# A change to a kernel

A Trainium2 kernel in raw Bass. Each change is traced through the code before it is run; then its result is given, and at the end why.

## The inputs

From the reference program:

~~~python
D_MODEL = 1024
BATCH = 1
SEQ = 1024
DEPTH = 1
DEC_BATCH = 8
DEC_SEQ = 4
PAST_LEN = 2048
PAGE_SIZE = 128
HEAD_DIM = 64
N_HEADS = 8
N_KV_HEADS = 2
GROUP = N_HEADS // N_KV_HEADS
ATTN_WIDTH = N_HEADS * HEAD_DIM
KV_WIDTH = N_KV_HEADS * HEAD_DIM
CMP_BLOCK = 64
CMP_HIDDEN = 128
SEL_BLOCK = CMP_BLOCK
N_SEL = 16
WINDOW = 512
WIN_QBLOCK = 128
SEL_QBLOCK = 64
ROT_DIM = HEAD_DIM // 4
ROPE_THETA = 500000.0
RNN_WIDTH = D_MODEL - ATTN_WIDTH
RNN_BLOCKS = 8
RNN_BLOCK_W = RNN_WIDTH // RNN_BLOCKS
CONV_W = 4
LRU_C = 8.0
D_FF = ((8 * D_MODEL + 3 * 256 - 1) // (3 * 256)) * 256
IN_COLS = 2 * RNN_WIDTH + ATTN_WIDTH + 6 * KV_WIDTH + 3 * N_HEADS
ATTN_SCALE = HEAD_DIM ** -0.5
EPS = 1e-6
NEG_INF = -1e30
FORCE_SCORE = 1e4
kernel_name = 'hymba_rglru_nsa_adaln_step'
~~~

## The kernel

This version passes the check below. Parts that the changes do not touch are left out, as marked.

~~~python
import math
from contextlib import ExitStack
import numpy as np
import concourse.bass as bass
from concourse import mybir
F32 = mybir.dt.float32
I32 = mybir.dt.int32
ALU = mybir.AluOpType
ACT = mybir.ActivationFunctionType
AX = mybir.AxisListType.X
ds = bass.ds
P = 128
D_MODEL = 1024
SEQ = 1024
DEC_BATCH = 8
# ... lines 16 to 19 left out
HEAD_DIM = 64
# ... lines 21 to 25 left out
BLOCK = 64
# ... lines 27 to 30 left out
HALF = ROT_DIM // 2
ROPE_THETA = 500000.0
RNN_WIDTH = D_MODEL - ATTN_WIDTH
# ... lines 34 to 40 left out
KD = D_MODEL // P
RS = DEC_BATCH * DEC_SEQ
ROWS = SEQ + RS
TILES = SEQ // P
NG = 3
GR = ROWS // NG
KR = RNN_WIDTH // P
KA = ATTN_WIDTH // P
KF = D_FF // P
COND = 1 + DEC_BATCH
KV_COLS = 6 * KV_WIDTH
NAT_COLS = KV_COLS + 3 * N_HEADS
Q_COL = 2 * RNN_WIDTH
# ... lines 54 to 56 left out
SG = DEC_BATCH // 4
# ... lines 58 to 61 left out
L_CHUNK = 8
N_LCH = BLOCK // L_CHUNK
# ... lines 64 to 74 left out
class Steps:
    def __init__(self, eng, sem):
        self.eng, self.sem, self.base, self.n = eng, sem, 0, 0
    def done(self, ins):
        ins.then_inc(self.sem, 1)
        self.n += 1
    def fence(self):
        self.eng.wait_ge(self.sem, self.base + self.n)
    def then(self, ins):
        self.done(ins)
        self.fence()
# ... lines 86 to 91 left out
def bcast(ap, axis, n):
    v = ap.unsqueeze(axis)
    shape = list(v.shape)
    shape[axis] = n
    return v.to_broadcast(shape)
def constants():
# ... lines 98 to 104 left out
    ct, st = np.ones((P, ROWS), f), np.zeros((P, ROWS), f)
# ... lines 106 to 114 left out
    nat = np.zeros((P, 2, TILES + 1, HALF), f)
    for t in range(TILES + 1):
        n = min(P, ROWS - t * P)
        nat[:n, 0, t], nat[:n, 1, t] = cos[t * P:t * P + n], sin[t * P:t * P + n]
    c["rope_nat"] = nat.reshape(P, -1)
# ... lines 120 to 128 left out
    m = np.zeros((P, SG, RS), f)
    for g in range(SG):
# ... lines 131 to 138 left out
    c["row_in_block"] = (np.arange(P)[:, None] % 2 * N_LCH + np.arange(N_LCH)[None, :]).astype(np.int32)
    c["part_in_page"] = (np.arange(P)[:, None] % 8 + np.zeros((1, DEC_BATCH), int)).astype(np.int32)
    return c
class Ctx:
    def __init__(self, nc, stack, dram):
        self.nc, self.stack, self.dram, self.made = nc, stack, dram, []
        self.psum = stack.enter_context(nc.psum_tensor("banks", [P, 8 * 512], F32))
        self.ps = [self.psum[:, j * 512:(j + 1) * 512] for j in range(8)]
    def sems(self, names):
        made = [self.nc.alloc_semaphore(name=n) for n in names.split()]
        self.made += made
        return made
    def recycle(self):
        self.nc.clear_and_free_semaphores(self.made)
        self.made = []
        self.nc.all_engine_barrier()
# ... lines 155 to 176 stand in the diff
        x_nat = sb(nc, st, "x_nat", [P, TILES + 1, D_MODEL])
        vec_nat = sb(nc, st, "vec_nat", [P, P])
        c_nat = sb(nc, st, "c_nat", [COND, D_MODEL])
        c_act = sb(nc, st, "c_act", [COND, D_MODEL])
        s_nat = sb(nc, st, "s_nat", [4 * DEC_BATCH, RNN_WIDTH])
# ... lines 182 to 187 stand in the diff
        @block.sync
        def _(sp):
            sp.dma_start(ident[:, :], d["ident"]).then_inc(ident_loaded, 16)
            sp.dma_start(c_nat[0:1, :], d["c_prompt"]).then_inc(cond_loaded, 16)
            sp.dma_start(c_nat[1:COND, :], d["c_sample"]).then_inc(cond_loaded, 16)
# ... lines 193 to 197 left out
            for q in range(EARLY // WC):
                sp.dma_start(w[q], w_view[:, :, q * WC * P:(q + 1) * WC * P]).then_inc(w_loaded[q], 16)
        @block.gpsimd
        def _(pool):
            pool.memset(ones[:, :], 1.0).then_inc(consts_set, 1)
            pool.memset(eps[:, :], EPS).then_inc(consts_set, 1)
            for name, (a, b) in VEC.items():
                src = d[name]
                while len(src.shape) > 1:
                    src = src.rearrange("a b -> (a b)") if len(src.shape) == 2 else src.rearrange("a b c -> (a b c)")
                pool.dma_start(vec_nat[a:b, :], src.rearrange("(r n) -> r n", n=P)).then_inc(vec_loaded, 16)
# ... lines 209 to 223 stand in the diff
        @block.tensor
        def _(pe):
            pe.wait_ge(ident_loaded, 16)
            pe.wait_ge(cond_ready, 1)
            for c in range(KD):
                t = pe.transpose(ps[5][:, c * COND:(c + 1) * COND], c_act[:, c * P:(c + 1) * P], ident[0:COND, 0:COND])
            t.then_inc(small_turned, 1)
            for t in range(TILES + 1):
                n = min(P, ROWS - t * P)
                pe.wait_ge(x_loaded[min(t // 4, 2)], 16)
                for h in range(2):
                    step = 2 * t + h
                    if step >= 4:
                        pe.wait_ge(x_copied_a if h else x_copied_v, (step - 4) // 2 + 1)
                    for c in range(4):
# ... lines 239 to 256 stand in the diff
                n = min(P, ROWS - t * P)
                act.wait_ge(x_turned, 2 * t + 2)
                act.activation(xT[:, 4:8, t * P:t * P + n],
                               ps[(2 * t + 1) % 4][:, :].rearrange("p (c n) -> p c n", c=4)[:, :, 0:n],
                               ACT.Copy).then_inc(x_copied_a, 1)
        @block.vector
        def _(dve):
            dve.wait_ge(small_turned, 1)
            dve.tensor_copy(cT[:, :, :], ps[5][:, 0:KD * COND].rearrange("p (c n) -> p c n", c=KD)).then_inc(small_copied, 1)
            for t in range(TILES + 1):
                n = min(P, ROWS - t * P)
                dve.wait_ge(x_turned, 2 * t + 1)
# ... lines 269 to 274 stand in the diff
            dve.tensor_copy(state[:, :, :], ps[6][:, 0:KR * 32].rearrange("p (c n) -> p c n", c=KR)).then_inc(small_copied, 1)
            dve.wait_ge(small_copied, 3)
            dve.wait_ge(pages_loaded, 16 * (SG + DEC_BATCH + 2))
            for g in range(SG):
                dve.scalar_tensor_tensor(page_rows[:, g, :], table[:, g:g + 1].to_broadcast([P, N_LCH]), 2 * N_LCH,
                                         iota[:, 0:N_LCH], ALU.mult, ALU.add).then_inc(pages_ready, 1)
# ... lines 281 to 287 stand in the diff
    nc, ps = k.nc, k.ps
    g_of, factors, shifts, ones, eps = adaln
    sq_ready, sq_used0, sq_used1, summed, root_ready, stepped, scaled, done_a = k.sems(
        " ".join(f"{tag}_{n}" for n in "sq_ready sq_used0 sq_used1 summed root_ready stepped scaled done_a".split()))
    sq_used = [sq_used0, sq_used1]
    NPART = len(parts)
    with ExitStack() as st:
        sq = [sb(nc, st, f"{tag}_sq{p}", [P, ROWS]) for p in range(2)]
        rstd = [sb(nc, st, f"{tag}_rstd{n}", [P, ROWS]) for n in range(NPART)]
        gain = sb(nc, st, f"{tag}_gain", [P, KD, COND])
        block = st.enter_context(nc.Block())
        @block.scalar
        def _(act):
# ... lines 301 to 307 left out
            for j, chunks in enumerate(parts):
                act.wait_ge(summed, j + 1)
                for g in range(NG):
                    r = act.activation(rstd[j][:, g * GR:(g + 1) * GR], ps[NG * j + g][:, 0:GR], ACT.Sqrt,
                                       bias=eps[:, 0:1], scale=1.0 / (P * len(chunks)))
                r.then_inc(root_ready, 1)
            if shifts is not None:
                for n, c in enumerate(c for chunks in parts for c in chunks):
                    act.wait_ge(scaled, n + 1)
                    act.activation(outs(c)[:, 0:SEQ], outs(c)[:, 0:SEQ], ACT.Identity, bias=shifts(c)[:, 0:1],
                                   scale=gain[:, c, 0:1]).then_inc(done_a, 1)
                act.wait_ge(done_a, KD)
        @block.tensor
        def _(pe):
            n = 0
            for j, chunks in enumerate(parts):
# ... lines 324 to 331 left out
                pe.sem_inc(summed, 1)
        @block.vector
        def _(dve):
            s = Steps(dve, stepped)
            if shifts is not None:
                s.done(dve.scalar_tensor_tensor(gain[:, :, :], factors, 1.0, bcast(g_of, 2, COND), ALU.add, ALU.mult))
            n = 0
            for j, chunks in enumerate(parts):
                dve.wait_ge(root_ready, j + 1)
                s.then(dve.reciprocal(rstd[j][:, :], rstd[j][:, :]))
                for c in chunks:
                    if shifts is None:
# ... lines 344 to 348 left out
            if shifts is not None:
                for n, c in enumerate(c for chunks in parts for c in chunks):
                    rows = outs(c)[:, SEQ:ROWS].rearrange("p (b s) -> p b s", b=DEC_BATCH)
                    dve.wait_ge(scaled, n + 1)
                    s.then(dve.tensor_tensor(rows, rows, bcast(gain[:, c, 1:COND], 2, DEC_SEQ), ALU.mult))
                    s.then(dve.tensor_tensor(rows, rows, bcast(shifts(c)[:, 1:COND], 2, DEC_SEQ), ALU.add))
            dve.wait_ge(scaled, sum(map(len, parts)))
def copy_chunk(dst):
    def take(dve, s, i, p, banks, tmp):
        for g in range(NG):
            r = dve.tensor_copy(dst[:, ds(i * 2 + p, 1), g * GR:(g + 1) * GR], banks[g].unsqueeze(1))
            if g < NG - 1:
                s.done(r)
        return r
    take.per = 2 * (NG - 1)
# ... lines 364 to 378 stand in the diff
        wa = sb(nc, st, "wa", [P, 2, KR, P])
# ... lines 380 to 386 stand in the diff
        last = sb(nc, st, "last", [P, KR, LAST])
        last_nat = i4[0:LAST, 0, 0:RNN_WIDTH]
        block = st.enter_context(nc.Block())
        @block.sync
        def _(sp):
            sp.wait_ge(cleared, 1)
            for j, w in enumerate(("lru_wa", "lru_wx")):
                for h in range(2):
# ... lines 395 to 404 stand in the diff
            sp.dma_start(d["new_conv_prompt"][0, 0], last_nat[0:3, :]).then_inc(stored, 16)
            sp.dma_start(d["new_conv_sample"][0].rearrange("b w n -> (b w) n"), last_nat[3:3 + n, :]).then_inc(stored, 16)
            sp.dma_start(d["new_lru_h_prompt"][0], last_nat[3 + n:4 + n, :]).then_inc(stored, 16)
            sp.dma_start(d["new_lru_h_sample"][0], last_nat[4 + n:LAST, :]).then_inc(stored, 16)
            sp.wait_ge(stored, 64)
        @block.gpsimd
        def _(pool):
# ... lines 412 to 424 stand in the diff
                if c:
                    pe.wait_ge(act_done, 2 * c)
                for j in range(2):
                    for g in range(NG):
# ... lines 429 to 437 stand in the diff
            m.then_inc(last_turned, 1)
# ... lines 439 to 444 stand in the diff
                    for g in range(NG):
# ... lines 446 to 451 stand in the diff
            act.wait_ge(decay_ready, 1)
            for c in range(KR):
# ... lines 454 to 467 stand in the diff
            s.done(dve.tensor_copy(xs[:, :, :, 0:3], state[:, :, 0:3 * DEC_BATCH].rearrange("p c (b w) -> p c b w", w=3)))
            s.then(dve.tensor_copy(xs[:, :, :, 3:], z_in[:, :, SEQ:ROWS].rearrange("p c (b s) -> p c b s", s=DEC_SEQ)))
            s.done(dve.tensor_copy(last[:, :, 0:3], z_in[:, :, SEQ - 3:SEQ]))
            s.done(dve.tensor_copy(last[:, :, 3:3 + 3 * DEC_BATCH].rearrange("p c (b w) -> p c b w", w=3), xs[:, :, :, DEC_SEQ:]))
            for c in range(KR):
                x, o = z_in[:, c, :], conv[:, c, :]
                so = o[:, SEQ:ROWS].rearrange("p (b s) -> p b s", s=DEC_SEQ)
                w = [V["conv_w"][:, j * KR + c:j * KR + c + 1] for j in range(CONV_W)]
                b = V["conv_b"][:, c:c + 1]
                s.done(dve.tensor_scalar(o[:, 0:SEQ], x[:, 0:SEQ], w[3], b, ALU.mult, ALU.add))
                s.then(dve.tensor_scalar(so, xs[:, c, :, 3:3 + DEC_SEQ], w[3], b, ALU.mult, ALU.add))
                for j in (2, 1, 0):
                    lag = 3 - j
                    s.done(dve.scalar_tensor_tensor(o[:, lag:SEQ], x[:, 0:SEQ - lag], w[j], o[:, lag:SEQ], ALU.mult, ALU.add))
                    r = dve.scalar_tensor_tensor(so, xs[:, c, :, j:j + DEC_SEQ], w[j], so, ALU.mult, ALU.add)
# ... lines 483 to 487 left out
            dve.wait_ge(rates_ready, 1)
            s.then(dve.tensor_scalar(t[:, 3, :], t[:, 1, :], 2.0, None, ALU.add))
            s.then(dve.reciprocal(t[:, 3, :], t[:, 3, :]))
            s.then(dve.tensor_tensor(t[:, 1, :], t[:, 1, :], t[:, 3, :], ALU.mult))
            s.then(dve.tensor_tensor(t[:, 3, :], t[:, 1, :], t[:, 1, :], ALU.mult))
            s.then(dve.tensor_scalar(t[:, 4, :], t[:, 3, :], 1.0 / 17, 1.0 / 15, ALU.mult, ALU.add))
            for n in (13, 11, 9, 7, 5, 3, 1):
                s.then(dve.tensor_tensor(t[:, 4, :], t[:, 4, :], t[:, 3, :], ALU.mult))
                s.then(dve.tensor_scalar(t[:, 4, :], t[:, 4, :], 1.0 / n, None, ALU.add))
            s.then(dve.scalar_tensor_tensor(t[:, 4, :], t[:, 4, :], 2.0, t[:, 1, :], ALU.mult, ALU.mult))
            s.then(dve.scalar_tensor_tensor(t[:, 5, :], t[:, 2, :], 0.0, t[:, 4, :], ALU.max, ALU.add))
            s.then(dve.tensor_scalar(t[:, 6, :], t[:, 5, :], -LRU_C, None, ALU.mult))
            dve.tensor_scalar(t[:, 7, :], t[:, 5, :], LRU_C, None, ALU.mult).then_inc(decay_ready, 1)
# ... lines 501 to 509 stand in the diff
                first_b = r4[:, c, SEQ:ROWS:DEC_SEQ]
                first_a = a4[:, c, SEQ:ROWS:DEC_SEQ]
                s.then(dve.tensor_tensor(t[:, 0:2, :].rearrange("p a b -> p (a b)"), first_a, state[:, c, 3 * DEC_BATCH:], ALU.mult))
                s.then(dve.tensor_tensor(first_b, first_b, t[:, 0:2, :].rearrange("p a b -> p (a b)"), ALU.add))
                s.then(dve.memset(first_a, 0.0))
                s.then(dve.tensor_tensor_scan(conv[:, c, :], a4[:, c, :], r4[:, c, :], 0.0, ALU.mult, ALU.add))
                s.done(dve.tensor_copy(last[:, c, 27:28], conv[:, c, SEQ - 1:SEQ]))
                s.done(dve.tensor_copy(last[:, c, 28:36], conv[:, c, SEQ + DEC_SEQ - 1:ROWS:DEC_SEQ]))
            s.fence()
            dve.sem_inc(last_ready, 1)
# ... lines 520 to 527 stand in the diff
            dve.tensor_copy(last_nat, ps[6][0:LAST, :]).then_inc(last_copied, 1)
def keys_and_values(k, hT, qT, qR, kvn, kT, gates, q_plain, q_rot, k_new, v_new, gate_rows, ident, kv_stored):
    nc, ps, d = k.nc, k.ps, k.dram
    (w_loaded, tabs_loaded, rot_summed, turned_taken, nat_summed, nat_v, nat_a, stepped, keys_ready, gates_ready,
     scratch_stored, gates_loaded, staged_clear, queries_rotated) = k.sems(
# ... lines 533 to 536 left out
    with ExitStack() as st:
# ... lines 538 to 548 left out
        def _(sp):
# ... lines 550 to 553 left out
            sp.dma_start(w[:, :, :], d["w_in"][0, :, NAT_COL:NAT_COL + NAT_COLS].rearrange("(k p) n -> p k n", p=P)
                         ).then_inc(w_loaded, 16)
            sp.wait_ge(nat_v, T9)
            sp.wait_ge(nat_a, T9)
            flat = {n: d[n].rearrange("x b s c h d -> (x b s) (c h d)") for n in
                    ("new_cmp_prompt", "new_cmp_sample", "new_sel_prompt", "new_sel_sample", "new_win_prompt")}
            W2 = 2 * KV_WIDTH
            sp.dma_start(flat["new_cmp_prompt"].rearrange("(t p) n -> p t n", p=P), kvn[:, 0:TILES, 0:W2]).then_inc(kv_stored, 16)
            sp.dma_start(flat["new_cmp_sample"], kvn[0:RS, TILES, 0:W2]).then_inc(kv_stored, 16)
            sp.wait_ge(keys_ready, 1)
            sp.dma_start(flat["new_sel_prompt"].rearrange("(t p) n -> p t n", p=P), kvn[:, 0:TILES, W2:2 * W2]).then_inc(kv_stored, 16)
            sp.dma_start(flat["new_sel_sample"], kvn[0:RS, TILES, W2:2 * W2]).then_inc(kv_stored, 16)
            sp.dma_start(flat["new_win_prompt"].rearrange("(t p) n -> p t n", p=P),
# ... lines 567 to 570 left out
            sp.wait_ge(kv_stored, 16 * (5 + DEC_BATCH))
        @block.tensor
        def _(pe):
# ... lines 574 to 582 left out
            pe.wait_ge(w_loaded, 16)
# ... lines 584 to 605 left out
        def _(act):
            for t in range(T9):
                n = rows_of(t)
                act.wait_ge(nat_summed, t + 1)
                bank = ps[2 * (t % 2) + 1]
# ... lines 611 to 619 left out
                act.activation(kvn[0:n, t, HN:KV_COLS], bank[0:n, 0:KV_COLS - HN], ACT.Copy).then_inc(nat_a, 1)
# ... lines 621 to 632 left out
            act.wait_ge(gates_loaded, 16 * SG * BT * N_KV)
        @block.vector
        def _(dve):
# ... lines 636 to 654 left out
            dve.sem_inc(queries_rotated, 1)
# ... lines 656 to 684 left out
            dve.sem_inc(keys_ready, 1)
# ... lines 686 to 696 left out
def compress(k, ck_s, cv_s, ck_p, cv_p, ident, page_rows, space):
    nc, ps, d = k.nc, k.ps, k.dram
    (w1_loaded0, w1_loaded1, rows_loaded00, rows_loaded01, rows_loaded10, rows_loaded11, p_loaded0, p_loaded1, multiplied,
     turned, copied_v, copied_a, zero_set, all_summed, bias_ready, hid_ready, w2_loaded, w2_clear, out_summed,
     out_taken) = k.sems(
# ... lines 702 to 709 left out
    STEPS = (SG + 1) * LP
# ... lines 711 to 715 left out
    with ExitStack() as st:
# ... lines 717 to 738 left out
        def _(sp):
# ... lines 740 to 745 left out
            with sp.Fori(0, TRIPS) as i:
                for p in range(2):
                    sp.wait_ge(multiplied, i * (2 * STEPS) + (p - 1) * STEPS + AHEAD)
                    for c in range(2):
                        sp.dma_start(w1[p][:, c, :, :], w1_view[:, c, ds(i * (2 * LP) + p * LP, LP), :]).then_inc(w1_loaded[p], 16)
                    sp.dma_start(prows[p][0:NBP, :], prompt_rows[:, ds(i * (2 * ROWF) + p * ROWF, ROWF)]).then_inc(p_loaded[p], 16)
                    for h in range(N_KV):
                        sp.dma_start(prows[p][NBP:NPB, :].rearrange("p (l c h d) -> p l c h d", c=2, h=N_KV, d=HEAD_DIM)[:, :, :, h],
                                     pe_enc[ds(i * (2 * L_CHUNK) + p * L_CHUNK, L_CHUNK)].unsqueeze(0)).then_inc(p_loaded[p], 16)
# ... lines 755 to 767 left out
        def _(pe):
# ... lines 769 to 771 left out
            pe.sem_inc(multiplied, AHEAD)
            with pe.Fori(0, TRIPS) as i:
                for p in range(2):
                    def turn(v):
                        at = p * STEPS + v
                        src, n = source(v, p)
                        if v == 0:
                            pe.wait_ge(w1_loaded[p], i * 32 + 32)
                            pe.wait_ge(rows_loaded[0][p], i * 16 + 16)
                        if v == LP:
                            pe.wait_ge(rows_loaded[1][p], i * 16 + 16)
                        for e in range(2):
                            for c in range(2):
                                m = pe.transpose(ps[4 + 2 * (at % 2) + e][:, c * n:(c + 1) * n], src[:, e, c, :], ident[0:n, 0:n])
                        m.then_inc(turned, 1)
                    def multiply(v):
                        at = p * STEPS + v
# ... lines 789 to 792 left out
                        pe.wait_ge(copied_v, i * (4 * STEPS) + 2 * at + 2)
                        pe.wait_ge(copied_a, i * (4 * STEPS) + 2 * at + 2)
# ... lines 795 to 826 left out
        def copy_turn(eng, copy, copied, e, i, p, v):
            at = p * STEPS + v
            n = counts[turn_of(v)[0]]
            eng.wait_ge(turned, i * (2 * STEPS) + at + 1)
            eng.wait_ge(multiplied, i * (2 * STEPS) + at - 1 + AHEAD)
# ... lines 832 to 848 left out
        def _(dve):
# ... lines 850 to 858 left out
            dve.tensor_copy(ck_s[:, :], ps[6][:, 0:SG * P]).then_inc(out_taken, 1)
            dve.tensor_copy(ck_p[:, :], ps[6][:, SG * P:SG * P + NBP]).then_inc(out_taken, 1)
# ... lines 861 to 866 left out
def prompt_attention(k, qT, qR, kvn, kT, gates, ck_p, cv_p, attn, ident):
    nc, ps, psum, d = k.nc, k.ps, k.psum, k.dram
    (masks_loaded, masks_cast, v_clear, v_spread, staged, scored, max_ready, probs_ready, turned0, turned1, copied0, copied1,
     out_summed, merged, stepped, cmp_scored, cmp_shifted, cmp_exp, cmp_probs, cmp_turned, cmp_copied, cmp_summed,
     cmp_merged, merged_half) = k.sems(" ".join("s6_" + n for n in (
# ... lines 872 to 881 left out
    with ExitStack() as st:
# ... lines 883 to 896 left out
        cT = pT[1][:, SEQ - 2 * P:SEQ].rearrange("p (a n) -> p a n", a=2)
# ... lines 898 to 911 left out
        def _(pe):
            pe.wait_ge(masks_cast, 3)
            pe.wait_ge(v_spread, 16 * HT * N_KV)
            with pe.Fori(0, KA) as i:
# ... lines 916 to 935 left out
                def turn(u):
                    pe.wait_ge(probs_ready, i * U + u + 1)
                    n = len(tiles_of[u])
                    if u >= 1:
                        pe.wait_ge(copied0, i * U + u)
                    for j in range(min(n, 4)):
                        m = pe.transpose(ps[4][:, j * P:(j + 1) * P], probs[u % 2][:, j * P:(j + 1) * P], ident[:, :])
                    m.then_inc(turned0, 1)
                    if second[u]:
                        if upto[u] >= 2:
                            pe.wait_ge(copied1, i * C1 + upto[u] - 1)
                        for j in range(4, n):
                            m = pe.transpose(ps[5][:, (j - 4) * P:(j - 3) * P], probs[u % 2][:, j * P:(j + 1) * P], ident[:, :])
                        m.then_inc(turned1, 1)
# ... lines 950 to 972 left out
                flat = cs[:, :, :, :].rearrange("p t h n -> p (t h n)")
# ... lines 974 to 988 left out
        def _(act):
            with act.Fori(0, KA) as i:
# ... lines 991 to 1001 left out
                def copy(u):
# ... lines 1003 to 1006 left out
                    act.activation(pT[u % 2][:, 0:n], ps[4][:, 0:n], ACT.Copy).then_inc(copied0, 1)
# ... lines 1008 to 1015 left out
        def _(dve):
# ... lines 1017 to 1026 left out
            with dve.Fori(0, KA) as i:
# ... lines 1028 to 1079 left out
                dve.tensor_copy(cT[:, :, :], ps[7][:, 0:2 * P].rearrange("p (a n) -> p a n", a=2)).then_inc(cmp_copied, 1)
# ... lines 1081 to 1097 left out
def sample_attention(k, q_plain, q_rot, k_new, v_new, gate_rows, ck_s, cv_s, page_parts, attn, ident, space, win_space,
                     score_space):
    nc, ps, d = k.nc, k.ps, k.dram
    (masks_loaded, kv_loaded, win_loaded, consts_set, misc_summed, misc_taken, k_turned, k_copied_v, k_copied_a, k_used,
     chunk_taken, exp_ready, exp_done, cmp_norm, probs_scaled, p_turned, p_copied_v, p_copied_a, p_used, opened, out_done,
     out_taken, out_stored, out_back, stepped) = k.sems(" ".join("s7_" + n for n in (
# ... lines 1104 to 1106 left out
    NS, NW = PAST_LEN + RS, WINDOW + RS
    CH = 5
    UN = CH * BT
    TURNS = [("cmp", 0, 0, False), ("win", 0, 4, False), ("win", 4, 1, True)] + [
# ... lines 1111 to 1114 left out
    with ExitStack() as st:
# ... lines 1116 to 1125 left out
        at = NS + NW + 2 * 4 * P
        mask_win = score_space[:, at:at + WP * P]
        square = NCAND * NCAND
        earlier = space[:, 0:square].rearrange("p (a b) -> p a b", a=NCAND)
# ... lines 1130 to 1143 left out
        def _(sp):
# ... lines 1145 to 1163 left out
            sp.wait_ge(out_back, 16 * SG * BT * N_KV)
        @block.gpsimd
        def _(pool):
# ... lines 1167 to 1174 left out
            pool.wait_ge(kv_loaded, 16 * DEC_BATCH)
        @block.tensor
        def _(pe):
            pe.wait_ge(consts_set, 1)
            pe.wait_ge(masks_loaded, 64)
            for g in range(SG):
# ... lines 1181 to 1205 left out
                def score(w):
                    c, b = unit(w)
                    n = g * UN + w
                    at = g * CH + c
                    copied(pe, k_copied_v, k_copied_a, n, 0)
                    if b == 0 and at >= 2:
                        pe.wait_ge(chunk_taken, at - 1)
                    pe.matmul(ps[at % 2][:, :], lhsT=q_rot[:, g * BT + b, :], rhs=kTs[n % 4][:, :], start=(b == 0),
                              stop=(b == BT - 1)).then_inc(k_used, 1)
                def turn_p(j):
                    br, tile, count, new = TURNS[j]
# ... lines 1217 to 1228 left out
                def pv(j):
                    br, tile, count, new = TURNS[j]
# ... lines 1231 to 1278 left out
        def copy_k(eng, copy, count, g, w):
# ... lines 1280 to 1283 left out
            copy(kTs[n % 4][:, :], ps[2 + n % 2]).then_inc(count, 1)
        def copy_p(eng, copy, count, g, j):
# ... lines 1286 to 1290 left out
            if br == "cmp" or new:
                copy(pT[n % 2][0:RS, 0, :], ps[4 + n % 2][0:RS, 0:P]).then_inc(count, 1)
            else:
                copy(pT[n % 2][:, :, :], ps[4 + n % 2].rearrange("p (a n) -> p a n", a=4)).then_inc(count, 1)
# ... lines 1295 to 1314 left out
        def _(dve):
            s = Steps(dve, stepped)
            dve.wait_ge(masks_loaded, 64)
            for g in range(SG):
# ... lines 1319 to 1334 left out
                def take_chunk(c):
                    at = g * CH + c
                    dve.wait_ge(k_used, g * UN + BT * (c + 1))
                    bank = ps[at % 2]
                    if c == 0:
                        dve.tensor_tensor(win[:, 0:WINDOW], bank, mask_win[:, :], ALU.add).then_inc(chunk_taken, 1)
                    else:
                        lay = "p (t k r) -> p t k r"
                        dve.tensor_tensor(sel[:, (c - 1) * 512:c * 512].rearrange(lay, t=4, r=4), bank.rearrange(lay, t=4, r=4),
                                          bcast(bcast(unselected[:, :], 1, 4), 3, 4), ALU.add).then_inc(chunk_taken, 1)
# ... lines 1345 to 1382 left out
def turn_attention(k, attn, merged, ident):
    nc, ps = k.nc, k.ps
    turned, copied_v, copied_a = k.sems("s8_turned s8_copied_v s8_copied_a")
    with nc.Block() as block:
# ... lines 1387 to 1395 left out
        def copy(eng, op, count, odd):
            for t in range(odd, TILES + 1, 2):
                n = min(P, ROWS - t * P)
                eng.wait_ge(turned, t + 1)
                op(merged[:, KR:KR + KA, t * P:t * P + n], ps[t % 4].rearrange("p (c n) -> p c n", c=KA)[:, :, 0:n]
                   ).then_inc(count, 1)
# ... lines 1402 to 1425 left out
def ffn_up(k, hT, hidden, space):
    nc, ps, d = k.nc, k.ps, k.dram
    loaded0, loaded1, used0, used1, gate_summed, summed, silu_done, taken = k.sems(
# ... lines 1429 to 1433 left out
    with ExitStack() as st:
# ... lines 1435 to 1438 left out
        def _(sp):
            with sp.Fori(0, TRIPS) as i:
                for p in range(2):
                    sp.wait_ge(used[p], i + 1)
                    for j in range(2):
                        sp.dma_start(w[p][j][:, :, :], views[j][:, :, ds(i * (2 * P) + p * P, P)]).then_inc(loaded[p], 16)
        @block.tensor
        def _(pe):
            pe.sem_inc(used[0], 1)
            pe.sem_inc(used[1], 1)
# ... lines 1449 to 1472 left out
        def _(dve):
            dve.sem_inc(taken, NG)
            with dve.Fori(0, TRIPS) as i:
                for p in range(2):
                    for g in range(NG):
# ... lines 1478 to 1483 left out
                        dve.tensor_tensor(hidden[:, ds(i * 2 + p, 1), g * GR:(g + 1) * GR], act_g[g].unsqueeze(1),
                                          ps[2 * g + 1][:, 0:GR].unsqueeze(1), ALU.mult).then_inc(taken, 1)
            dve.wait_ge(taken, NG + TRIPS * BODY)
def store_rows(k, yT, ident, win_copied):
    nc, ps, d = k.nc, k.ps, k.dram
    turned, copied_v, copied_a, *rows_stored = k.sems("s14_turned s14_copied_v s14_copied_a s14_stored0 s14_stored1 s14_stored2 s14_stored3")
    with ExitStack() as st:
# ... lines 1491 to 1503 left out
        def copy(eng, op, count, h):
            for t in range(TILES + 1):
# ... lines 1506 to 1509 left out
                op(y[t % 4][0:n, h * 512:(h + 1) * 512], ps[(2 * t + h) % 8][0:n, :]).then_inc(count, 1)
# ... lines 1511 to 1536 left out
def project_split(k, tag, KC, H, loads, x_hi, x_lo, source, groups, take, space=None):
    nc, ps = k.nc, k.ps
# ... lines 1539 to 1541 left out
    loaded0, loaded1, hi_done, lo_done, used, x_hi_done, x_lo_done, taken0, taken1, stepped = k.sems(
# ... lines 1543 to 1545 left out
    with ExitStack() as st:
# ... lines 1547 to 1564 left out
        def _(pe):
            if source is not None:
                pe.wait_ge(x_lo_done, KC)
            pe.sem_inc(used, 2)
# ... lines 1569 to 1593 left out
        def _(dve):
# ... lines 1595 to 1609 left out
            dve.sem_inc(lo_done, 2)
            dve.sem_inc(taken[0], 1)
            dve.sem_inc(taken[1], 1)
# ... lines 1613 to 1622 left out
def add_gated_rows(xT, gate, groups):
    def take(dve, s, i, p, banks, tmp):
        at = i * 2 + p
        for bank, (x0, x1) in zip(banks, groups):
# ... lines 1627 to 1642 left out
def ffn(k, hT, xT, gate):
    nc, ps, d = k.nc, k.ps, k.dram
    (loaded0, loaded1, hi_done, lo_done, used, h_hi_done, h_lo_done, gate_summed, silu_done, mixed, hid_hi_done,
     hid_lo_done, taken, stepped) = k.sems(" ".join("s11_" + n for n in (
# ... lines 1647 to 1649 left out
    UP, HALVES = KF, 2
    HB = KF // HALVES
# ... lines 1652 to 1655 left out
    with ExitStack() as st:
# ... lines 1657 to 1667 left out
        def _(sp):
            sp.wait_ge(lo_done, 2)
            for g in range(NG):
# ... lines 1671 to 1678 left out
                with sp.Fori(0, KD // 2) as i:
                    for n in range(2 * HALVES):
                        sp.wait_ge(lo_done, i * (2 * HALVES) + b0 + n + 1)
                        k0, at = n % HALVES * HB, i * (2 * P) + n // HALVES * P
# ... lines 1683 to 1686 left out
        def _(pe):
            pe.sem_inc(used, 2)
# ... lines 1689 to 1716 left out
        def _(act):
# ... lines 1718 to 1725 left out
            def up_trip(i, g, last):
                b0, u0 = g * BLOCKS, g * UP
                for p in range(2):
# ... lines 1729 to 1733 left out
                    split_hi(act, hid_hi[:, ds(i * 2 + p, 1), :], silu[p][:, :].unsqueeze(1)).then_inc(hid_hi_done, 1)
# ... lines 1735 to 1755 left out
        def _(dve):
# ... lines 1757 to 1785 left out
            for sem in (lo_done, mixed, hid_lo_done, taken):
                dve.sem_inc(sem, 2)
# ... lines 1788 to 1802 left out
def hymba_step(nc, dram):
    with ExitStack() as outer:
        k = Ctx(nc, outer, dram)
        ident = sb(nc, outer, "ident_m", [P, P])
# ... lines 1807 to 1812 left out
        cT = sb(nc, outer, "cT", [P, KD, COND])
        kv_stored, win_copied = k.sems("kv_stored win_copied")
# ... lines 1815 to 1842 left out
        def load_z(sp, i, p, h, w):
            at = i * (2 * P) + p * P
            return [sp.dma_start(w[:, q * KB // 2:(q + 1) * KB // 2, :],
                                 w_in[:, h * KB + q * KB // 2:h * KB + (q + 1) * KB // 2, ds(at, P)]) for q in range(2)]
        def load_q(sp, i, p, h, w):
            at = i * (2 * HEAD_DIM) + Q_COL + p * HEAD_DIM
# ... lines 1849 to 1919 left out
~~~

## The check

Each version is built for the chip and then run in the instruction-level simulator with its race detector on. The run must end, and the outputs must be finite and agree with the reference within bounds. A version can fail by a data race, a semaphore race, a deadlock, NaN or inf, wrong values, a read of memory that it has not written, or a refusal by the build. The simulator fills memory that was never written with NaN and refuses most reads of bytes that still belong to an earlier tile.

## Change 1, to the kernel above

~~~diff
--- before.py
+++ after.py
@@ -155,22 +155,25 @@
 def sb(nc, stack, name, shape, dt=F32):
     return stack.enter_context(nc.sbuf_tensor(name, shape, dt))
 WC = 4
-LATE_WC = 2
+LATE_WC = 1
 EARLY = 2 * KD
-def factor_products(pe, bank, at, w, cT, n):
+def factor_sums(pe, out, w, cT):
+    for c in range(KD):
+        m = pe.matmul(out, lhsT=cT[:, c, :], rhs=w[:, c, :], start=(c == 0), stop=(c == KD - 1))
+    return m
+def turn_factors(pe, bank, at, nat, ident, n):
     for m in range(n):
-        for c in range(KD):
-            mm = pe.matmul(bank[:, ds(at * COND + m * COND, COND)], lhsT=w[:, c, m * P:(m + 1) * P], rhs=cT[:, c, :],
-                           start=(c == 0), stop=(c == KD - 1))
-    return mm
+        r = pe.matmul(bank[:, ds(at * COND + m * COND, COND)], lhsT=nat[:, m * P:(m + 1) * P], rhs=ident[0:COND, 0:COND],
+                      start=True, stop=True)
+    return r
 def load_and_condition(k, xT, mods, vec, state, cT, ident, ones, eps, page_rows, page_parts, win_copied, spaces):
     nc, ps, d = k.nc, k.ps, k.dram
     (ident_loaded, vec_loaded, cond_loaded, state_loaded, x_loaded0, x_loaded1, x_loaded2, w_loaded0, w_loaded1, w_loaded2, w_loaded3,
-     cond_ready, small_turned, small_copied, x_turned, x_copied_v, x_copied_a, mods_summed,
+     cond_ready, small_turned, small_copied, x_turned, x_copied_v, x_copied_a, mods_summed, mods_copied, mods_turned,
      consts_set, pages_loaded, pages_ready) = k.sems(
         "s1_ident_loaded s1_vec_loaded s1_cond_loaded s1_state_loaded s1_x_loaded0 s1_x_loaded1 s1_x_loaded2 "
         "s1_w_loaded0 s1_w_loaded1 s1_w_loaded2 s1_w_loaded3 s1_cond_ready s1_small_turned s1_small_copied s1_x_turned s1_x_copied_v "
-        "s1_x_copied_a s1_mods_summed s1_consts_set s1_pages_loaded s1_pages_ready")
+        "s1_x_copied_a s1_mods_summed s1_mods_copied s1_mods_turned s1_consts_set s1_pages_loaded s1_pages_ready")
     x_loaded, w_loaded = [x_loaded0, x_loaded1, x_loaded2], [w_loaded0, w_loaded1, w_loaded2, w_loaded3]
     w_view = d["w_ada"][0].rearrange("(k p) n -> p k n", p=P)
     with ExitStack() as st:
@@ -182,6 +185,7 @@
         w = [space[:, p * KD * WC * P:(p + 1) * KD * WC * P].rearrange("p (k n) -> p k n", k=KD)
              for space in spaces for p in range(2)]
         assert len(w) * WC == EARLY
+        f_nat = sb(nc, st, "early_nat", [COND, EARLY // WC, WC * P])
         table = sb(nc, st, "page_table", [P, SG + DEC_BATCH], I32)
         iota = sb(nc, st, "page_iota", [P, N_LCH + DEC_BATCH], I32)
         block = st.enter_context(nc.Block())
@@ -209,15 +213,6 @@
             pool.dma_start(s_nat[0:3 * DEC_BATCH, :], d["state_conv"][0].rearrange("b w n -> (b w) n")
                            ).then_inc(state_loaded, 16)
             pool.dma_start(s_nat[3 * DEC_BATCH:4 * DEC_BATCH, :], d["state_lru_h"][0]).then_inc(state_loaded, 16)
-            flat = d["page_table"].rearrange("b j -> (b j)")
-            for g in range(SG):
-                pool.dma_start(table[:, g:g + 1], bcast(flat[g * P // 2:(g + 1) * P // 2], 1, 2).unsqueeze(2),
-                               allow_slow_non_contiguous=True).then_inc(pages_loaded, 16)
-            for b in range(DEC_BATCH):
-                pool.dma_start(table[:, SG + b:SG + b + 1], bcast(d["page_table"][b], 1, 8).unsqueeze(2),
-                               allow_slow_non_contiguous=True).then_inc(pages_loaded, 16)
-            pool.dma_start(iota[:, 0:N_LCH], d["row_in_block"]).then_inc(pages_loaded, 16)
-            pool.dma_start(iota[:, N_LCH:], d["part_in_page"]).then_inc(pages_loaded, 16)
             pool.dma_start(d["new_win_sample"][0].rearrange("b s c h d -> b s (c h d)")[:, 0:WINDOW - DEC_SEQ, :],
                            d["state_win_kv"][0].rearrange("b s c h d -> b s (c h d)")[:, DEC_SEQ:, :]).then_inc(win_copied, 16)
             pool.wait_ge(consts_set, 2)
@@ -239,18 +234,35 @@
                         m = pe.transpose(ps[step % 4][:, c * P:c * P + n], x_nat[0:n, t, (4 * h + c) * P:(4 * h + c + 1) * P],
                                          ident[0:n, 0:n])
                     m.then_inc(x_turned, 1)
+            pe.wait_ge(small_copied, 1)
+            for q in range(EARLY // WC):
+                pe.wait_ge(w_loaded[q], 16)
+                if q == 0:
+                    pe.wait_ge(x_copied_v, TILES + 1)
+                    pe.wait_ge(x_copied_a, TILES + 1)
+                factor_sums(pe, ps[q][0:COND, :], w[q], cT).then_inc(mods_summed, 1)
+                if q:
+                    pe.wait_ge(mods_copied, q)
+                    turn_factors(pe, ps[7], (q - 1) * WC, f_nat[:, q - 1, :], ident, WC)
+            pe.wait_ge(mods_copied, EARLY // WC)
+            turn_factors(pe, ps[7], EARLY - WC, f_nat[:, EARLY // WC - 1, :], ident, WC).then_inc(mods_turned, 1)
             pe.wait_ge(vec_loaded, 16 * len(VEC))
             pe.transpose(ps[4][:, 0:N_VEC], vec_nat[0:N_VEC, :], ident[0:N_VEC, 0:N_VEC]).then_inc(small_turned, 1)
             pe.wait_ge(state_loaded, 32)
             for c in range(KR):
                 t = pe.transpose(ps[6][:, c * 32:(c + 1) * 32], s_nat[:, c * P:(c + 1) * P], ident[0:32, 0:32])
             t.then_inc(small_turned, 1)
-            pe.wait_ge(small_copied, 1)
-            for q in range(EARLY // WC):
-                pe.wait_ge(w_loaded[q], 16)
-                factor_products(pe, ps[7], q * WC, w[q], cT, WC).then_inc(mods_summed, 1)
         @block.scalar
         def _(act):
+            flat = d["page_table"].rearrange("b j -> (b j)")
+            for g in range(SG):
+                act.dma_start(table[:, g:g + 1], bcast(flat[g * P // 2:(g + 1) * P // 2], 1, 2).unsqueeze(2),
+                               allow_slow_non_contiguous=True).then_inc(pages_loaded, 16)
+            for b in range(DEC_BATCH):
+                act.dma_start(table[:, SG + b:SG + b + 1], bcast(d["page_table"][b], 1, 8).unsqueeze(2),
+                               allow_slow_non_contiguous=True).then_inc(pages_loaded, 16)
+            act.dma_start(iota[:, 0:N_LCH], d["row_in_block"]).then_inc(pages_loaded, 16)
+            act.dma_start(iota[:, N_LCH:], d["part_in_page"]).then_inc(pages_loaded, 16)
             act.wait_ge(cond_loaded, 32)
             act.activation(c_act[:, :], c_nat[:, :], ACT.Silu).then_inc(cond_ready, 1)
             for t in range(TILES + 1):
@@ -269,6 +281,9 @@
                 dve.tensor_copy(xT[:, 0:4, t * P:t * P + n],
                                 ps[(2 * t) % 4][:, :].rearrange("p (c n) -> p c n", c=4)[:, :, 0:n]
                                 ).then_inc(x_copied_v, 1)
+            for q in range(EARLY // WC):
+                dve.wait_ge(mods_summed, q + 1)
+                dve.tensor_copy(f_nat[:, q, :], ps[q][0:COND, :]).then_inc(mods_copied, 1)
             dve.wait_ge(small_turned, 2)
             dve.tensor_copy(vec[:, :], ps[4][:, 0:N_VEC]).then_inc(small_copied, 1)
             dve.wait_ge(small_turned, 3)
@@ -281,7 +296,7 @@
             dve.scalar_tensor_tensor(page_parts[:, :], table[:, SG:], 8, iota[:, N_LCH:], ALU.mult, ALU.add
                                      ).then_inc(pages_ready, 1)
             dve.wait_ge(pages_ready, SG + 1)
-            dve.wait_ge(mods_summed, EARLY // WC)
+            dve.wait_ge(mods_turned, 1)
             dve.tensor_tensor(mods[:, 0:EARLY, :], ps[7][:, 0:EARLY * COND].rearrange("p (m c) -> p m c", m=EARLY),
                               bcast(vec[:, 0:EARLY], 2, COND), ALU.add)
 def norm_rows(k, tag, parts, sources, outs, adaln=None):
@@ -364,15 +379,15 @@
     return take
 def rg_lru(k, z_in, z_gate, vec, state, mods, cT, ident):
     nc, ps, d = k.nc, k.ps, k.dram
+    SLOTS = KR
     (cleared, loaded, conv_done, stepped, summed, act_done, rates_ready, last_ready, last_turned, last_copied, stored,
-     abs_ready, decay_ready, ada_loaded0, ada_loaded1, ada_summed0, ada_summed1) = k.sems(
+     abs_ready, decay_ready, ada_summed, ada_copied, ada_turned, *ada_loaded) = k.sems(
         "s3_cleared s3_loaded s3_conv_done s3_stepped s3_summed s3_act_done s3_rates_ready s3_last_ready s3_last_turned "
         "s3_last_copied s3_stored s3_abs_ready s3_decay_ready "
-        "s3_ada_loaded0 s3_ada_loaded1 s3_ada_summed0 s3_ada_summed1")
-    ada_loaded, ada_summed = [ada_loaded0, ada_loaded1], [ada_summed0, ada_summed1]
+        "s3_ada_summed s3_ada_copied s3_ada_turned s3_ada_loaded0 s3_ada_loaded1 s3_ada_loaded2 s3_ada_loaded3")
     ada_view = d["w_ada"][0].rearrange("(k p) n -> p k n", p=P)
     LATE = 6 * KD - EARLY
-    PAIRS = LATE // LATE_WC // 2
+    ROUNDS = LATE // LATE_WC // SLOTS
     V = {n: vec[:, a:b] for n, (a, b) in VEC.items()}
     LAST = 3 + 3 * DEC_BATCH + 1 + DEC_BATCH
     with ExitStack() as st:
@@ -380,7 +395,8 @@
         r4 = sb(nc, st, "r4", [P, KR, ROWS])
         i4 = sb(nc, st, "i4", [P, KR, ROWS])
         conv = sb(nc, st, "conv", [P, KR, ROWS])
-        w_ada = [sb(nc, st, f"late_ada{p}", [P, KD, LATE_WC * P]) for p in range(2)]
+        w_ada = [sb(nc, st, f"late_ada{p}", [P, KD, LATE_WC * P]) for p in range(SLOTS)]
+        f_nat = sb(nc, st, "late_nat", [COND, SLOTS, LATE_WC * P])
         a4 = z_in[:, :, :]
         xs = sb(nc, st, "xs", [P, KR, DEC_BATCH, CONV_W - 1 + DEC_SEQ])
         t = sb(nc, st, "lru_small", [P, 8, KR])
@@ -395,10 +411,10 @@
                     b = h * RNN_BLOCK_W
                     sp.dma_start(wa[b:b + RNN_BLOCK_W, j, :, b:b + RNN_BLOCK_W],
                                  d[w][0].rearrange("(c h) a e -> h a c e", h=2)[h]).then_inc(loaded, 16)
-            with sp.Fori(0, PAIRS) as i:
-                for p in range(2):
-                    sp.wait_ge(ada_summed[p], i + 1)
-                    sp.dma_start(w_ada[p][:, :, :], ada_view[:, :, ds(i * (2 * LATE_WC * P) + (EARLY + p * LATE_WC) * P, LATE_WC * P)]
+            with sp.Fori(0, ROUNDS) as i:
+                for p in range(SLOTS):
+                    sp.wait_ge(ada_summed, i * SLOTS + p + 1)
+                    sp.dma_start(w_ada[p][:, :, :], ada_view[:, :, ds(i * (SLOTS * LATE_WC * P) + (EARLY + p * LATE_WC) * P, LATE_WC * P)]
                                  ).then_inc(ada_loaded[p], 16)
             sp.wait_ge(last_copied, 1)
             n = 3 * DEC_BATCH
@@ -412,13 +428,15 @@
             pool.memset(wa[:, :, :, :], 0.0).then_inc(cleared, 1)
         @block.tensor
         def _(pe):
-            def factors(i):
-                for p in range(2):
-                    pe.wait_ge(ada_loaded[p], i * 16 + 16)
-                    factor_products(pe, ps[7], i * (2 * LATE_WC) + p * LATE_WC, w_ada[p], cT, LATE_WC
-                                    ).then_inc(ada_summed[p], 1)
-            pe.sem_inc(ada_summed[0], 1)
-            pe.sem_inc(ada_summed[1], 1)
+            def factors(i, p):
+                pe.wait_ge(ada_loaded[p], i * 16 + 16)
+                pe.wait_ge(ada_copied, i * SLOTS + p + 1)
+                factor_sums(pe, ps[6][p % 2 * 32:p % 2 * 32 + COND, 0:LATE_WC * P], w_ada[p], cT).then_inc(ada_summed, 1)
+            def turn(i, p):
+                pe.wait_ge(ada_copied, i * SLOTS + p + 3)
+                turn_factors(pe, ps[7], i * (SLOTS * LATE_WC) + p * LATE_WC, f_nat[:, p, :], ident, LATE_WC).then_inc(ada_turned, 1)
+            pe.sem_inc(ada_summed, SLOTS)
+            pe.sem_inc(ada_turned, SLOTS)
             pe.wait_ge(loaded, 64)
             for c in range(KR):
                 pe.wait_ge(conv_done, c + 1)
@@ -429,9 +447,17 @@
                         m = pe.matmul(ps[NG * j + g][:, 0:GR], lhsT=wa[:, j, c, :], rhs=conv[:, c, g * GR:(g + 1) * GR],
                                       start=True, stop=True)
                     m.then_inc(summed, 1)
-                factors(c)
-            with pe.Fori(0, PAIRS - KR) as i:
-                factors(i + KR)
+                for n in (2 * c, 2 * c + 1):
+                    factors(n // SLOTS, n % SLOTS)
+                    if n:
+                        turn((n - 1) // SLOTS, (n - 1) % SLOTS)
+            turn(2 * KR // SLOTS - 1, SLOTS - 1)
+            with pe.Fori(0, ROUNDS - 2 * KR // SLOTS) as i:
+                for p in range(SLOTS):
+                    factors(i + 2 * KR // SLOTS, p)
+                    if p:
+                        turn(i + 2 * KR // SLOTS, p - 1)
+                turn(i + 2 * KR // SLOTS, SLOTS - 1)
             pe.wait_ge(last_ready, 1)
             for c in range(KR):
                 m = pe.transpose(ps[6][0:LAST, c * P:(c + 1) * P], last[:, c, :], ident[:, :])
@@ -439,6 +465,14 @@
         @block.scalar
         def _(act):
             s = Steps(act, act_done)
+            blocks = iter(range(ROUNDS * SLOTS))
+            def take_factors(count):
+                for _ in range(count):
+                    n = next(blocks)
+                    act.wait_ge(ada_summed, SLOTS + n + 1)
+                    act.wait_ge(ada_turned, n + 1)
+                    act.activation(f_nat[:, n % SLOTS, :], ps[6][n % 2 * 32:n % 2 * 32 + COND, 0:LATE_WC * P], ACT.Copy
+                                   ).then_inc(ada_copied, 1)
             for c in range(KR):
                 for j, (dst, b) in enumerate(((r4, "lru_ba"), (i4, "lru_bx"))):
                     act.wait_ge(summed, 2 * c + j + 1)
@@ -446,6 +480,7 @@
                         r = act.activation(dst[:, c, g * GR:(g + 1) * GR], ps[NG * j + g][:, 0:GR], ACT.Sigmoid,
                                            bias=V[b][:, c:c + 1])
                     s.done(r)
+                take_factors(2)
             act.wait_ge(abs_ready, 1)
             act.activation(t[:, 1, :], t[:, 0, :], ACT.Exp).then_inc(rates_ready, 1)
             s.fence()
@@ -454,14 +489,19 @@
                 s.done(act.activation(a4[:, c, :], r4[:, c, :], ACT.Exp, scale=t[:, 6, c:c + 1]))
                 s.fence()
                 s.done(act.activation(r4[:, c, :], r4[:, c, :], ACT.Tanh, scale=t[:, 7, c:c + 1]))
+                take_factors(2)
             for c in range(KR):
                 act.wait_ge(rates_ready, 2 + c)
-                s.done(act.activation(r4[:, c, :], r4[:, c, :], ACT.Sqrt, scale=2.0))
+                s.done(act.activation(r4[:, c, :], r4[:, c, :], ACT.Sqrt))
+                take_factors(1)
             for c in range(KR):
                 s.done(act.activation(z_gate[:, c, :], z_gate[:, c, :], ACT.Gelu_apprx_tanh))
+                take_factors(3)
+            assert next(blocks, None) is None
         @block.vector
         def _(dve):
             s = Steps(dve, stepped)
+            dve.sem_inc(ada_copied, 2)
             lam = V["lru_lambda"]
             s.then(dve.tensor_scalar(t[:, 2, :], lam, -1.0, None, ALU.mult))
             dve.tensor_tensor(t[:, 0, :], lam, t[:, 2, :], ALU.min).then_inc(abs_ready, 1)
@@ -501,9 +541,8 @@
             for c in range(KR):
                 dve.wait_ge(act_done, 2 * KR + 2 * c + 2)
                 s.then(dve.tensor_tensor(conv[:, c, :], conv[:, c, :], i4[:, c, :], ALU.mult))
-                s.then(dve.tensor_scalar(i4[:, c, :], r4[:, c, :], 1.0, None, ALU.add))
-                s.then(dve.reciprocal(i4[:, c, :], i4[:, c, :]))
-                dve.tensor_tensor(r4[:, c, :], r4[:, c, :], i4[:, c, :], ALU.mult).then_inc(rates_ready, 1)
+                s.then(dve.tensor_tensor(i4[:, c, :], a4[:, c, :], a4[:, c, :], ALU.mult))
+                dve.scalar_tensor_tensor(r4[:, c, :], i4[:, c, :], 1.0, r4[:, c, :], ALU.add, ALU.mult).then_inc(rates_ready, 1)
             for c in range(KR):
                 dve.wait_ge(act_done, 4 * KR + c + 1)
                 s.then(dve.tensor_tensor(r4[:, c, :], r4[:, c, :], conv[:, c, :], ALU.mult))
@@ -520,8 +559,7 @@
             for c in range(KR):
                 dve.wait_ge(act_done, 5 * KR + c + 1)
                 s.done(dve.tensor_tensor(z_gate[:, c, :], conv[:, c, :], z_gate[:, c, :], ALU.mult))
-            for p in range(2):
-                dve.wait_ge(ada_summed[p], PAIRS + 1)
+            dve.wait_ge(ada_turned, (ROUNDS + 1) * SLOTS)
             dve.tensor_tensor(mods[:, EARLY:, :], ps[7][:, 0:LATE * COND].rearrange("p (m c) -> p m c", m=LATE),
                               bcast(vec[:, EARLY:6 * KD], 2, COND), ALU.add)
             dve.wait_ge(last_turned, 1)
~~~

### Trace

1. The hunks, in order.
 - Constants and helpers: `LATE_WC` goes from 2 to 1. `factor_products` becomes `factor_sums` (output [COND, cols]) plus `turn_factors` (identity matmul to [P, COND]). Semaphores `mods_copied`, `mods_turned` are added.
 - `f_nat` "early_nat" [9, 4, 512] is added.
 - Page-table and iota DMAs leave pool and go to act.
 - PE early factors use banks 0 to 3, then bank 7, before the vec and state transposes. DVE copies to `f_nat` and then waits on `mods_turned`.
 - `rg_lru`: four `w_ada` slots, late `f_nat` [9, 4, 128], and semaphores `ada_summed`, `ada_copied`, `ada_turned`, `ada_loaded[0..3]`. Bank 6 quadrants 0 and 1 hold the sums, bank 7 the turned result.
 - ACT gains `take_factors`; `Sqrt` loses scale 2.0. DVE computes `a4*a4` and `(i4+1)*r4`. The final wait is on `ada_turned`.

2. Helper shapes. `factor_sums`: `lhsT=cT[:, c, :]` is [128, 9] and `rhs=w[:, c, :]` is [128, 512] early and [128, 128] late, so the output is [9, 512] or [9, 128], within one bank. It accumulates over 8 chunks with start on the first. `turn_factors`: `lhsT` [9, 128], `rhs` identity [9, 9], output [128, 9], which equals nat transposed. That is the layout formerly written at the same `at * COND + m * COND`. Bank 7 uses 144 columns early and 288 late.

3. Is each early bank free? The x transposes use `ps[step % 4]`. At q=0 PE waits `x_copied_v` and `x_copied_a` for 9 each, the full counts of the two copy loops (TILES+1 = 9). `cT` is ready at `small_copied >= 1`. This closes.

4. Early handshake. q=0: sums to bank 0, `mods_summed`=1. q=1: sums to bank 1, wait `mods_copied >= 1`, turn `f_nat[:,0]` to factors 0..3. q=3: turn `f_nat[:,2]` to 8..11. Then wait 4 and turn `f_nat[:,3]` at 12..15, incrementing `mods_turned`. DVE copies q after `mods_summed >= q+1`, from another bank than the one PE writes next. Could DVE wait for something behind it? Its copy loop precedes `small_turned >= 2`, and PE puts those transposes after the turns: same order, no cycle. Bank 7 starts clear bits, not data, and no group there accumulates over two matmuls, so earlier columns survive.

5. Page DMAs on act. The queue is now HWDGE. The Trainium skill bars casts and accumulates from it. The iota tables are int32 into I32; the dtype of `page_table` in DRAM is not printed. Twelve DMAs of 16 give 192, and DVE waits `16 * (SG + DEC_BATCH + 2)` = 192, the complete total, so completion order does not matter. Descriptors number 128 runs at most per load, far below 65,535. `table` and `iota` have no earlier writer in the block.

6. Space. The early stage grows by 8192 bytes per partition. In `rg_lru`, `w_ada` stays 16384 (4·8·128·4 against 2·8·256·4) and `f_nat` adds 2048. The total with the outer allocations cannot be formed from the printed lines.

7. SP in `rg_lru`. LATE = 32, ROUNDS = 8. Block n = 4i+p waits `ada_summed >= n+1`; PE starts it at 4. n=0..3 pass, n=4 needs 5, meaning factor 0 has read slot 0. n=31 needs 32, factor 27. The column is (16+n)·128. `ada_loaded[p]` has one DMA in flight, waited as 16i+16. This closes.

8. Bank 6 slots. Factor n waits `ada_copied >= n+1`, with 2 from DVE: n=0,1 pass, n=2 needs 3, copy 0. n=31 needs 32, copy 29. The half is `p % 2`, equal to `n % 2` since SLOTS is even, and ACT reads `n % 2 * 32` after `ada_summed >= n+5`, i.e. factor n. So same-quadrant write and read are ordered both ways.

9. Do PE and ACT collide in bank 6? Factor 1 may write partitions 32..40 while ACT reads 0..8. The Trainium skill's PSUM page says different quadrants of one bank run clean, and start clears bits only in quadrants written. Nine rows stay in one quadrant. Output start 32 is a legal column tile. Suspicion closed by the `* 32` offset.

10. `f_nat` slots. Copy n waits `ada_turned >= n+1`, initial 4: copy 4 needs turn 0. Turn n waits `ada_copied >= n+3`, i.e. copies 0..n. Both read-after-write and write-after-read are covered.

11. Can `ada_copied`'s two incrementers confuse a wait? ACT's first increment needs factor 0, which needs DVE's 2. Every ACT increment therefore follows DVE's, and ACT's own are in order. `ada_summed` and `ada_turned` get PE increments only, the seeding ones first.

12. Deadlock. PE trip c: gate matmuls, factors 2c, turn 2c-1, factors 2c+1, turn 2c. ACT trip c needs only `summed` before taking copies 2c, 2c+1. Factor 2c+1 needs copy 2c-1 from the previous trip; turn 2c needs copy 2c, which needs factor 2c and turn 2c-4. All are earlier. After c=3, `turn(1, 3)` is block 7. Fori runs 6 trips: blocks 8..31, each trip turning its four; the last wait is 34 = 2+32. ACT copies total 8+8+4+12 = 32, matching the assert. ACT's later phases wait on DVE `rates_ready`, and DVE in these phases waits on `act_done`, never on PE until `ada_turned`. `last_ready` blocks PE only after turn 31, and SP finishes its loads before `last_copied`. No cycle.

13. Tail. DVE waits `ada_turned >= 36` = 4+32, after all bank 7 writes. The `last` transposes reuse bank 6 from partition 0; the last turn already implied copy 31, so no ACT read of bank 6 is left. `act_done` counts are unchanged because `take_factors` uses other semaphores.

14. Algebra. With x = 8·sp·r, a = exp(-x) and r4 = tanh(x), the old form gave 2·tanh/(1+tanh) = 1-exp(-2x). The new form gives (1+a²)·tanh = 1-a², the same without scale 2. `a4` is finished by ACT before the `2 * KR + 2 * c + 2` wait. `i4` is overwritten after the fenced multiply into `conv`, and read after another fence. `memset(first_a, 0.0)` comes in the later loop, so it does not spoil a².

15. Names: the `rg_lru` tuple takes 16 names plus 4 starred, and the strings give 13+3+4. Stage 1's additions stand in the same order in both. Register expressions such as `(i + 2) * 4 + p` have the form of the former `factors(i + KR)`.

16. Forecast. No fault follows from the printed lines. The riskiest new access is ACT's read of bank 6 beside PE's write to it, closed by the quadrant offset together with `ada_copied >= n+1`. The remaining doubts are the unprinted dtype of `page_table`, the unseen space total and how strictly the detector treats banks. A pass is expected.

Verdict before the run: it passes the check (chance of passing: 83 in 100).

### Result

The version passed the check.

## Why change 1 passed

A near version failed with a data race:

~~~text
PsumBankConflict: PSUM bank conflict (core 0): Activation READ(banks) and the earlier PE WRITE(banks) both use PSUM bank 6, partitions 0-31, and nothing orders them: the earlier instruction is PE instruction #1043 and engine Activation is only synchronized with PE instructions through #1035.
Prior Instruction I-1064 :  PE Matmult out=[dt.float32@banks_set+3200:[[4096, 9], [1, 128]]] in=[dt.float32@late_ada1_set+896:[[1024, 128], [1, 128]], dt.float32@cT_set+63:[[72, 128], [1, 9]]] start_tensor_calc=False stop_tensor_calc=True tile_size=(128, 32) tile_position=(0, 0)  update:S[s3_ada_summed]++1
[cut]
~~~

From that version to this one:

~~~diff
--- before.py
+++ after.py
@@ -432,5 +432,5 @@
                 pe.wait_ge(ada_loaded[p], i * 16 + 16)
                 pe.wait_ge(ada_copied, i * SLOTS + p + 1)
-                factor_sums(pe, ps[6][0:COND, p % 2 * LATE_WC * P:(p % 2 + 1) * LATE_WC * P], w_ada[p], cT).then_inc(ada_summed, 1)
+                factor_sums(pe, ps[6][p % 2 * 32:p % 2 * 32 + COND, 0:LATE_WC * P], w_ada[p], cT).then_inc(ada_summed, 1)
             def turn(i, p):
                 pe.wait_ge(ada_copied, i * SLOTS + p + 3)
@@ -472,5 +472,5 @@
                     act.wait_ge(ada_summed, SLOTS + n + 1)
                     act.wait_ge(ada_turned, n + 1)
-                    act.activation(f_nat[:, n % SLOTS, :], ps[6][0:COND, n % 2 * LATE_WC * P:(n % 2 + 1) * LATE_WC * P], ACT.Copy
+                    act.activation(f_nat[:, n % SLOTS, :], ps[6][n % 2 * 32:n % 2 * 32 + COND, 0:LATE_WC * P], ACT.Copy
                                    ).then_inc(ada_copied, 1)
             for c in range(KR):
~~~

The easiest place to break is bank 6. PE may write the sums of factor n+1 while ACT copies those of factor n, because `pe.wait_ge(ada_copied, i * SLOTS + p + 1)` with DVE's initial 2 requires, for factor n+1, only copies through n-1. Both sides therefore address `ps[6][p % 2 * 32:p % 2 * 32 + COND, ...]` or its `n % 2` twin: even factors use partitions 0 to 8, odd ones 32 to 40. Those lie in different quadrants, and the wait orders reuse of each one.

The near version kept both factors on partitions 0 to 8 and separated them by columns. Its message names PE's write at `banks_set+3200`, which is 6·512 + 128, from `late_ada1_set`: an odd factor, with ACT ordered only through #1035. The gap to #1043 is 8, one factor's matmuls with no turn between, so the pair is likely factor 1's last matmul and the copy of factor 0.

The deciding rule is in both the message ("bank 6, partitions 0-31") and the Trainium skill's PSUM page: two engines collide by bank and 32-partition quadrant, even at disjoint columns, while different quadrants of one bank run clean. By that page the near version would risk wrong data on a chip; not run there.

The trace in hindsight. The forecast was right. Step 9 decided it, with the `* 32` offset, and step 8 supplied the ordering inside each quadrant; both match the near version's message. The recounts hold: factor 31 waits for 32, so copies 0 to 29; turn 31 waits for 34; DVE waits for 36; ACT copies 8+8+4+12 = 32 blocks. The pass settles, for the build and simulator, the doubts left open in steps 5, 6 and 16: the `page_table` dtype on the act queue, the space total, and how the detector treats banks. Steps 5 and 6 rested on unprinted lines and said so. Step 12's claim about DVE's waits also passes over left-out lines of `rg_lru`, without saying so.

To carry over. When a change double-buffers matmul results inside one PSUM bank while another engine reads the other half, check that the halves lie in different 32-partition quadrants, not merely different columns, and that waits order the reuse of each half.
